# A change to a kernel

A Trainium2 kernel in Tile. Each change is traced through the code before it is run; then its result is given, and at the end why.

## The inputs

From the reference program:

~~~python
D_MODEL = 1024
BATCH = 1
SEQ = 512
DEPTH = 1
D_MIX = 2 * D_MODEL
D_CONV = D_MIX // 2
D_LRU = D_MIX - D_CONV
CONV_GROUPS = 8
LRU_HEADS = 8
LRU_HEAD_DIM = D_LRU // LRU_HEADS
CONV_KERNEL = 31
SHORT_CONV = 4
LRU_C = 8.0
D_IN = 3 * D_CONV + 2 * D_LRU
EPS = 1e-6
N_META = 16
GRID_W = 64
Q_BLOCK = 128
ROPE_THETA = 10000.0
MLA_HEADS = 4
Q_LORA = 256
KV_LORA = 128
NOPE_DIM = 128
ROPE_DIM = 64
V_DIM = 128
QK_DIM = NOPE_DIM + ROPE_DIM
GQA_HEADS = 4
GQA_KV_HEADS = 2
GQA_DIM = 128
AXIAL_HALF = GQA_DIM // 2
MLA_WIDTH = MLA_HEADS * V_DIM
GQA_WIDTH = GQA_HEADS * GQA_DIM
MIX_WIDTH = MLA_WIDTH + GQA_WIDTH
IN_SPLITS = (Q_LORA, KV_LORA, ROPE_DIM, GQA_HEADS * GQA_DIM, GQA_KV_HEADS * GQA_DIM, GQA_KV_HEADS * GQA_DIM)
IN_COLS = sum(IN_SPLITS)
IN_OFFSETS = tuple(int(o) for o in np.cumsum(IN_SPLITS)[:-1])
N_EXPERTS = 32
TOP_K = 4
D_FF = D_MODEL
SWIGLU_LIMIT = 7.0
SWIGLU_ALPHA = 1.702
RMS_EPS = 1e-6
LN_EPS = 1e-5
DEEPNORM_ALPHA = (2.0 * DEPTH) ** 0.25
def setup_inputs(seed=0):
    out = dict(first_inputs(seed))
    for name, value in second_inputs(seed + 1).items():
        if name != "x":
            out[name + "_2"] = value
    return out
def setup_inputs(seed=0):
    import zlib
    import numpy as np
    out = dict(_drawn_inputs(seed))
    spreads = {}
    factors = {'dw_b': 4.444,
     'cln_b': 6.888,
     'pw2_b': 3.803,
     'br': 8.0,
     'bi': 4.67,
     'g_q_a_2': 4.67,
     'g_q_gqa_2': 5.606,
     'g_k_gqa_2': 5.089,
     'b_router_2': 3.538,
     'b_gate_up_2': 8.0,
     'b_down_2': 6.41,
     'ln2_b_2': 2.853}
    for name, (base, spread) in spreads.items():
        noise = np.random.default_rng([zlib.crc32(name.encode()), seed]).standard_normal(out[name].shape)
        drawn = base * np.exp(spread * noise) if base else spread * noise
        out[name] = __import__('jax').numpy.asarray(drawn.astype(out[name].dtype))
    for name, factor in factors.items():
        out[name] = (out[name] * factor).astype(out[name].dtype)
    return out
~~~

## The kernel

This version passes the check below. Parts that the changes do not touch are left out, as marked.

~~~python
from contextlib import ExitStack
import numpy as np
import concourse.bass as bass
import concourse.tile as tile
from concourse import mybir
from concourse._compat import with_exitstack
F32 = mybir.dt.float32
F32R = mybir.dt.float32r
BF16 = mybir.dt.bfloat16
I32 = mybir.dt.int32
AF = mybir.ActivationFunctionType
OP = mybir.AluOpType
PSUM = bass.MemoryType.PSUM
DRAM = bass.MemoryType.DRAM
D = 1024
S = 512
NM = 16
NK = S + NM
HK = NK // 2
NE = 32
EPS = 1e-6
# ... lines 22 to 32 stand in the diff
    pos = np.concatenate([np.arange(NM, NK), np.arange(NM)]).astype(f)
    t = np.arange(S)
    row = np.concatenate([t // 64, np.full(NM, -1)]).astype(f)
    col = np.concatenate([t % 64, np.arange(NM)]).astype(f)
    def block(p):
        ang = (p[None, :] * inv[:, None]).astype(f)
        c, s = np.cos(ang).astype(f), np.sin(ang).astype(f)
        return np.concatenate([c, c]), np.concatenate([-s, s])
    cm, sm = block(pos)
    cr, sr = block(row)
    cc, sc = block(col)
# ... lines 44 to 57 left out
class Weights:
    def __init__(self, nc, pools, slots):
        self.nc, self.slots = nc, list(slots)
        self.parts = [(pools, f"wpart{i}") for i in range(2)]
        self.todo, self.raw, self.part = [], [], []
    def add(self, *loads, split=True, n=2048):
        self.todo.append((loads, split, n))
    def issue(self):
        if not self.todo:
            return
        loads, split, n = self.todo.pop(0)
        pool, tag = slot = self.slots.pop(0)
        t = pool.tile([128, 2048], F32, tag=tag, name="wraw", bufs=1)
        for view, src in loads:
            self.nc.sync.dma_start(out=view(t), in_=src)
        self.raw.append((t, split, n, slot))
# ... lines 74 to 76 left out
    def split(self):
        t, s, n, slot = self.raw.pop(0)
        if not s:
            self.part.append((t, slot))
            return
        self.slots.append(slot)
        pool, tag = slot = self.parts.pop(0)
        self.parts.append(slot)
# ... lines 85 to 87 left out
        self.nc.vector.tensor_tensor(out=lo[:, :n], in0=t[:, :n], in1=hi[:, :n].bitcast(F32), op=OP.subtract)
        self.part.append((hi, lo))
        self.issue()
    def release(self, slot):
        self.slots.append(slot)
        self.issue()
    def ahead(self, n):
        while len(self.part) < n and self.raw:
            self.split()
    def get(self, ahead=1):
        self.ahead(1 + ahead)
        return self.part.pop(0)
@with_exitstack
def block_kernel(ctx, tc, A, out, dbg=None, upto=99):
# ... lines 102 to 107 left out
    const = ctx.enter_context(tc.tile_pool(name="const", bufs=1))
    ps = ctx.enter_context(tc.tile_pool(name="ps", bufs=1, space=PSUM))
    dram = ctx.enter_context(tc.tile_pool(name="dram", bufs=1, space=DRAM))
    wp = ctx.enter_context(tc.tile_pool(name="wp", bufs=3))
    msch = ctx.enter_context(ExitStack())
    msch.enter_context(tc.manual_schedule())
    def psa(name="pa", shape=(128, 512)):
        return ps.tile(list(shape), F32, tag="a", name=name, bufs=4)
    def pss(name="pss"):
        return ps.tile([128, 2, 512], F32, tag="s", name=name, bufs=2)
# ... lines 118 to 122 left out
    def split(pl, src, shape, tag, bufs=None, hi_engine=None):
        hi = pl.tile(shape, F32R, tag=tag + "h", name=tag + "h", bufs=bufs)
        lo = pl.tile(shape, F32R, tag=tag + "l", name=tag + "l", bufs=bufs)
        split_to(hi, lo, src)
        return hi, lo
    def split_to(hi, lo, src):
        act.copy(out=hi, in_=src)
        dve.tensor_tensor(out=lo, in0=src, in1=hi.bitcast(F32), op=OP.subtract)
    def bcast(v, pl, tag, bufs=None):
        t = pl.tile([128, D], F32, tag=tag, name=tag, bufs=bufs)
        pool.dma_start(out=t, in_=bass.AP(tensor=v.tensor, offset=v.offset, ap=[[0, 128], [1, D]]))
        return t
    RAW, RAWX = 2, 6
    W = Weights(nc, wp, [(wp, f"wraw{i}") for i in range(RAW)])
    def flat(t):
        return t
    def k8(t, n=256):
        return t[:, :8 * n].rearrange("p (k n) -> p k n", k=8)
    def kn(k, n):
        return lambda t: t[:, :k * n].rearrange("p (k n) -> p k n", k=k)
    mod_w, w_in, w_out = A["mod_w"][0], A["w_in"][0], A["w_out"][0]
    def add_cols(w, c0, n=256):
        W.add((kn(8, n), w[:, c0:c0 + n].rearrange("(k p) n -> p k n", p=128)), n=8 * n)
    for c in range(8):
        W.add(*[(lambda t, q_=q_: k8(t)[:, :, 128 * q_:128 * q_ + 128],
                 w_in[:, 1024 * q_ + 128 * c:1024 * q_ + 128 * c + 128].rearrange("(k p) n -> p k n", p=128))
# ... lines 149 to 164 stand in the diff
    def cols_of(w, c0, n):
        return w[:, c0:c0 + n].rearrange("(k p) n -> p k n", p=128)
    W.add((lambda t: k8(t)[:, :, 0:192], cols_of(w_in2, 256, 192)),
          (lambda t: k8(t)[:, :, 192:256], cols_of(w_in2, 384, 64)))
    add_cols(w_in2, 960)
    add_cols(w_in2, 0)
    add_cols(w_in2, 448)
    add_cols(w_in2, 704)
    add_cols(w_in2, 1216)
    qb4 = w_qb.rearrange("(k p) (h n) -> k p h n", p=128, h=4)
    W.add(*[(lambda t, k=k: t[:, 768 * k:768 * k + 512].rearrange("p (h n) -> p h n", h=4), qb4[k][:, :, 0:128])
# ... lines 176 to 178 left out
    W.add((kn(1, 1024), w_kvb.rearrange("(k p) n -> p k n", p=128)), n=1024)
    b_gu, b_dn = A["b_gate_up_2"][0], A["b_down_2"][0]
    for src, n in ((b_gu, 2 * D), (b_dn, D)):
        W.add(*[(lambda t, q_=q_, n=n: t[32 * q_:32 * q_ + 32, 0:n], src) for q_ in range(2)], split=False)
    for hf in range(2):
        for g in range(2):
            W.add((kn(4, 512), w_o[512 * g:512 * g + 512, 512 * hf:512 * hf + 512]
                   .rearrange("(k p) n -> p k n", p=128)))
    w_gu, w_dn = A["w_gate_up_2"][0], A["w_down_2"][0]
    NI = NE + NXS
    G, DN = [(0, q_) for q_ in range(4)] + [(1, q_) for q_ in range(4)], [(2, q_) for q_ in range(4)]
# ... lines 190 to 192 left out
    def add_pass(n, of):
        for e, g, q_ in passes(n):
            gu, dn = of(e)
            w = dn if g == 2 else gu[:, 1024 * g:1024 * g + 1024]
            W.add((kn(2, 1024), w[256 * q_:256 * q_ + 256, :].rearrange("(k p) n -> p k n", p=128)))
# ... lines 198 to 200 left out
    pB = st.enter_context(tc.tile_pool(name="pB", bufs=1))
    px = pX.enter_context(tc.tile_pool(name="px", bufs=1))
    R = px.tile([128, 4, 128], F32, name="R")
    pool.memset(R, 0.0)
    x_in = A["x"][0]
    xt = [px.tile([128, D], F32, name=f"x{i}") for i in range(4)]
    for i in range(4):
        sp.dma_start(out=xt[i], in_=x_in[128 * i:128 * i + 128, :])
    mod_u = []
    for k in range(8):
# ... lines 211 to 234 stand in the diff
    dve.memset(eps[:, 1:2], LN_EPS)
    ones = const.tile([128, 128], F32, name="ones")
    dve.memset(ones, 1.0)
    inv1k = const.tile([128, 128], F32, name="inv1k")
    dve.memset(inv1k, 1.0 / D)
    nT = px.tile([128, 8, S], F32, name="nT")
    ss = const.tile([128, 64], F32, name="ss")
    for i in range(4):
        junk = px.tile([128, D], F32, tag="junk", name="junk", bufs=2)
# ... lines 244 to 251 stand in the diff
        pe.transpose(pt[:, 0:128], R[:, i, :], ident)
        act.copy(out=C[:, i, :], in_=pt[:, 0:128])
    def col(c0, n=1, t=0):
# ... lines 255 to 295 stand in the diff
    pX.close()
    pA = stA.enter_context(tc.tile_pool(name="pA", bufs=1))
    z, t_, q, po, tm = V[:, 5], V[:, 6], V[:, 7], V[:, 8], V[:, 9]
    dve.tensor_scalar(out=tm, in0=lam, scalar1=-1.0, scalar2=None, op0=OP.mult)
    dve.tensor_tensor(out=z, in0=lam, in1=tm, op=OP.min)
    act.activation(out=z, in_=z, func=AF.Exp)
    dve.tensor_scalar(out=po, in0=z, scalar1=2.0, scalar2=None, op0=OP.add)
    dve.reciprocal(out=po, in_=po)
    dve.tensor_tensor(out=t_, in0=z, in1=po, op=OP.mult)
    dve.tensor_tensor(out=q, in0=t_, in1=t_, op=OP.mult)
# ... lines 306 to 312 left out
    dve.tensor_scalar(out=cvec, in0=tm, scalar1=-LRU_C, scalar2=None, op0=OP.mult)
    dve.tensor_scalar(out=ncvec, in0=tm, scalar1=LRU_C, scalar2=None, op0=OP.mult)
    bg = []
    def drain(n):
        for _ in range(min(n, len(bg))):
            bg.pop(0)()
    def proj(o, w, m, xs, nk, n):
        (wh, wl) = w
        wv = [t[:, :nk * n].rearrange("p (k n) -> p k n", k=nk) for t in (wh, wl)]
        for k in range(nk):
            mm3(o, [t[:, k, 128 * m:128 * m + 128] for t in wv], [t[:, k, :] for t in xs], k == 0, k == nk - 1)
    acc = pA.tile([128, 8, S], F32, tag="acc", name="acc")
    scs = pA.tile([128, 8, S], F32, tag="scs", name="scs")
    r8 = pA.tile([128, 8, S], F32, tag="r8", name="r8")
    ylru = pA.tile([128, 8, S], F32, tag="ylru", name="ylru")
    VV = 13
    def vv(name):
# ... lines 330 to 349 stand in the diff
        proj(pcv, w, 0, (hh, hl), 8, 256)
        proj(pcg, w, 1, (hh, hl), 8, 256)
        sg = pA.tile([128, S], F32, tag="sg", name="sg", bufs=2)
# ... lines 353 to 362 stand in the diff
    lxb = pA.tile([128, 2, S + 4], F32, tag="lx", name="lx")
    def lru_in(p):
        wx = W.get(1)
        for m in range(2):
            c = 2 * p + m
# ... lines 368 to 374 stand in the diff
            drain(DR_LX)
            for j in range(3):
                dve.scalar_tensor_tensor(out=xs, in0=lx[:, j:j + S], scalar=sc_w[:, 8 * j + c:8 * j + c + 1], in1=xs,
# ... lines 378 to 385 stand in the diff
            mm3(pi, [t[:, 256 + 128 * (c % 2):384 + 128 * (c % 2)] for t in wri], xsp[c], True, True)
            ix = ixs[c] = vv("ixs")[:, 0:S]
            act.activation(out=r8[:, c, :], in_=pr, func=AF.Sigmoid, bias=br[:, c:c + 1])
# ... lines 389 to 397 stand in the diff
            act.activation(out=dst[:, c, :], in_=p_, func=AF.Silu)
# ... lines 399 to 460 stand in the diff
            c = 2 * i + m
            pp = psa("pp")
# ... lines 463 to 478 stand in the diff
    vec = pA.tile([128, 4, D], F32, tag="r8", name="vec")
    gb, fin, leg, leb = [vec[:, i, :] for i in range(4)]
    for t, v in ((gb, A["mod_b"][0, 2048:3072]), (fin, A["final_g"]), (leg, A["ln_emb_g_2"]), (leb, A["ln_emb_b_2"])):
        pool.dma_start(out=t, in_=bass.AP(tensor=v.tensor, offset=v.offset, ap=[[0, 128], [1, D]]))
    for hf in range(2):
        pg = pss("pg")[:, 0, :]
        pe.matmul(pg, ones, gacc[:, 512 * hf:512 * hf + 512], start=True, stop=True)
        dve.scalar_tensor_tensor(out=gb[:, 512 * hf:512 * hf + 512], in0=pg, scalar=1.0,
                                 in1=gb[:, 512 * hf:512 * hf + 512], op0=OP.add, op1=OP.add)
    pO = pA
    x2 = pB.tile([128, 4, D], F32, tag="hl", name="x2")
    pool.dma_start(out=x2, in_=x_in.rearrange("(i p) d -> p i d", p=128))
    yb = pA.tile([128, 4, 2, S], F32R, tag="scs", name="yb")
    def ln_stats(pl, src, n, dst, e):
        bs = pl.tile([128, 2, 6], F32, tag="bs", name="bs", bufs=2)
        for q_ in range(2):
            dve.bn_stats(out=bs[:n, q_, :], in_=src[:, 512 * q_:512 * q_ + 512])
        mv = pl.tile([128, 2], F32, tag="mv", name="mv", bufs=2)
        dve.bn_aggr(out=mv[:n], in_=bs[:n])
        act.activation(out=dst[:, 0:1], in_=mv[:n, 1:2], func=AF.Sqrt, bias=eps[:n, e:e + 1])
        dve.reciprocal(out=dst[:, 0:1], in_=dst[:, 0:1])
        dve.scalar_tensor_tensor(out=dst[:, 1:2], in0=mv[:n, 0:1], scalar=-1.0, in1=dst[:, 0:1],
# ... lines 501 to 504 left out
    hm = pB.tile([NM, D], F32, tag="hm", name="hm")
    pool.dma_start(out=hm, in_=A["meta_tokens_2"])
    ln_stats(pO, hm, NM, ss[0:NM, 16:18], 1)
    dve.tensor_scalar(out=hm, in0=hm, scalar1=ss[0:NM, 16:17], scalar2=ss[0:NM, 17:18], op0=OP.mult, op1=OP.add)
    affine(hm, NM, leg, leb)
    acc8 = [psa("po0"), psa("po1"), psa("po2"), psa("po3")]
    s2 = [pss("po4"), pss("po5")]
    po = [s2[0], s2[1], acc8[0:2], acc8[2:4]]
    def po_(i, hf):
        return po[i][:, hf, :] if i < 2 else po[i][hf]
    def yparts(u):
        ys = []
        for n in (2 * u, 2 * u + 1):
            src = yc[:, n, :] if n < 8 else ylru[:, n - 8, :]
            ys.append([yb[:, n % 4, 0, :], yb[:, n % 4, 1, :]])
            split_to(*ys[-1], src)
        return ys
    def out_mm(u, w, ys, i):
        for kk in range(2):
            for hf in range(2):
                mm3(po_(i, hf), [t[:, 128 * i:128 * i + 128] for t in ys[kk]],
                    [t[:, 1024 * kk + 512 * hf:1024 * kk + 512 * hf + 512] for t in w], u == 0 and kk == 0,
                    u == 7 and kk == 1)
    ys = yparts(0)
    for u in range(6):
        w = W.get(1)
# ... lines 531 to 534 left out
    w6, w7 = W.get(1), W.get(0)
    y7 = yparts(7)
    h = pB.tile([128, 4, D], F32, tag="hh", name="h")
    h_d = dram.tile([S, D], F32, name="h_d")
    def emb(i):
        hi_ = h[:, i, :]
        for hf in range(2):
            sl_ = slice(512 * hf, 512 * hf + 512)
            dve.tensor_tensor(out=h[:, i, sl_], in0=po_(i, hf), in1=gb[:, sl_], op=OP.mult)
        dve.tensor_tensor(out=hi_, in0=hi_, in1=x2[:, i, :], op=OP.add)
        junk = pA.tile([128, D], F32, tag="lx", name="junk2")
        act.activation(out=junk, in_=hi_, func=AF.Square, accum_out=ss[:, 20 + i:21 + i])
        act.activation(out=ss[:, 24 + i:25 + i], in_=ss[:, 20 + i:21 + i], func=AF.Sqrt, scale=1.0 / D, bias=eps[:, 0:1])
        dve.reciprocal(out=ss[:, 28 + i:29 + i], in_=ss[:, 24 + i:25 + i])
        dve.scalar_tensor_tensor(out=hi_, in0=hi_, scalar=ss[:, 28 + i:29 + i], in1=fin, op0=OP.mult, op1=OP.mult)
        dump(f"x1_{i}", hi_)
        st_ = ss[:, 32 + 2 * i:34 + 2 * i]
        ln_stats(pO, hi_, 128, st_, 1)
        act.activation(out=hi_, in_=hi_, func=AF.Identity, scale=st_[:, 0:1], bias=st_[:, 1:2])
# ... lines 554 to 565 left out
    scr = pB.tile([128, 8, S], F32, tag="hl", name="scr").rearrange("p a b -> p (a b)")
    rope = scr[:, 0:4 * NK].rearrange("p (t n) -> p t n", t=4)
    pool.dma_start(out=rope, in_=A["t_rope"])
# ... lines 569 to 573 left out
    for i in range(4):
        pt = pss("pth")
        for k in range(8):
            pe.transpose(pt[:, k // 4, 128 * (k % 4):128 * (k % 4) + 128], h[:, i, 128 * k:128 * k + 128], ident)
        src = pt.rearrange("p a (k n) -> p (a k) n", k=4)
        split_to(hT[0][:, :, 128 * i:128 * i + 128], hT[1][:, :, 128 * i:128 * i + 128], src)
    pt = psa("pthm")
    for k in range(8):
        pe.transpose(pt[:, 16 * k:16 * k + 16], hm[:, 128 * k:128 * k + 128], ident[0:NM, 0:NM])
    split_to(hT[0][:, :, S:], hT[1][:, :, S:], pt[:, 0:128].rearrange("p (k n) -> p k n", k=8))
    scr2 = pB.tile([128, 8, S], F32, tag="hh", name="scr2").rearrange("p a b -> p (a b)")
# ... lines 585 to 592 left out
    def zproj(w, n, cols, meta):
        wv = [t[:, :8 * n].rearrange("p (k n) -> p k n", k=8) for t in w]
        if meta:
            o = pss("pz")
            for q_ in range(2):
                for k in range(8):
                    mm3(o[:, q_, 0:HK], [cols(t[:, k, :]) for t in wv],
                        [t[:, k, HK * q_:HK * q_ + HK] for t in hT], k == 0, k == 7)
            return wide(o)
        o = psa("pz")
# ... lines 603 to 605 left out
    def cslice(c0):
        return lambda t: t[:, c0:c0 + 128]
    stat = const.tile([128, 2, 40], F32, name="stat")
    pool.memset(stat, 1.0)
    def colsum(pst, n0, sq, ntile):
        for i in range(ntile):
            m = 128 if i < 4 else NM
            pe.matmul(pst[0:m, 8 * i + n0:8 * i + n0 + 1], sq[:, 128 * i:128 * i + m], ones[:, 0:1],
                      start=True, stop=True)
    def swapped(parts, n):
        if n == S:
            o = psa("psw")
# ... lines 618 to 620 left out
        o = pss("psw")
        for q_ in range(2):
            sl_ = slice(HK * q_, HK * q_ + HK)
            pe.matmul(o[:, q_, 0:HK], permr, parts[0][:, sl_], start=True, stop=False)
            pe.matmul(o[:, q_, 0:HK], permr, parts[1][:, sl_], start=False, stop=True)
# ... lines 626 to 634 left out
    def normed(zc, n0, pst, n):
        o = pss("pbc")
        of = []
        for i in range(5):
            m = 128 if i < 4 else NM
            f0 = 128 * i
            while f0 < 128 * i + m:
                f1 = min(128 * i + m, HK if f0 < HK else NK)
                q_ = f0 // HK
                pe.matmul(o[:, q_, f0 - HK * q_:f1 - HK * q_],
                          stat[0:m, 1, 8 * i + n0:8 * i + n0 + 1].to_broadcast([m, 128]),
                          ident[0:m, f0 - 128 * i:f1 - 128 * i], start=True, stop=True)
                f0 = f1
        dve.tensor_tensor(out=w2(zc[:, 0:NK]), in0=w2(zc[:, 0:NK]), in1=wide(o), op=OP.mult)
    def stat_rsqrt(pst, c0, c1, ntile):
        for lo_, hi_, m in ((0, 4, 128), (4, 5, NM)):
            if lo_ >= ntile:
                continue
            src = pst[0:m, 8 * lo_:8 * hi_].rearrange("p (i c) -> p i c", c=8)[:, :, c0:c1]
            d0 = stat[0:m, 0, 8 * lo_:8 * hi_].rearrange("p (i c) -> p i c", c=8)[:, :, c0:c1]
            d1 = stat[0:m, 1, 8 * lo_:8 * hi_].rearrange("p (i c) -> p i c", c=8)[:, :, c0:c1]
            act.activation(out=d0, in_=src, func=AF.Sqrt, bias=eps[0:m, 0:1])
            dve.reciprocal(out=d1, in_=d0)
    def square(src, n, scale):
        t = tmp()
        act.activation(out=shp(t, n), in_=src, func=AF.Square, scale=scale)
        return t
    R128 = 128.0 ** -0.5
    pst = psa("pst")
    w = W.get(1)
    pk = zproj(w, 256, cslice(0), True)
    kvz = keep(0)
    act.activation(out=w2(kvz), in_=pk, func=AF.Copy, scale=g_kv_a)
# ... lines 668 to 671 left out
    w = W.get(1)
    kg = []
    for g in range(2):
        pk = zproj(w, 256, cslice(128 * g), True)
        t = keep(2 + g)
        act.activation(out=w2(t), in_=pk, func=AF.Copy, scale=g_k_g)
        colsum(pst, 1 + g, square(pk, NK, R128), 5)
        kg.append(t)
    stat_rsqrt(pst, 0, 3, 5)
    kr = split(p1, kpe, [128, NK], "kr")
    rotate(kpe, kr, NK, 0)
    split_to(kr[0], kr[1], kpe)
    normed(kvz, 0, None, NK)
    kvn = split(p1, kvz, [128, NK], "kvn")
    kgp = []
    for g in range(2):
        kp = split(pG, kg[g], [128, NK], f"kgp{g}")
        rotate(kg[g], kp, NK, 1)
        normed(kg[g], 1 + g, None, NK)
        split_to(kp[0], kp[1], kg[g])
        kgp.append(kp)
    pst = psa("pst2")
    w = W.get(1)
    qa = []
    for m in range(2):
        pq = zproj(w, 256, cslice(128 * m), False)
        t = tmp()
        act.activation(out=t[:, 0:S], in_=pq, func=AF.Copy, scale=g_q_a[:, m:m + 1])
        colsum(pst, m, square(pq, S, 1.0 / 16), 4)
        qa.append(split(p1, t[:, 0:S], [128, S], f"qa{m}"))
    qgp = []
    for u in range(2):
        w = W.get(1)
        for m in range(2):
# ... lines 706 to 708 left out
            act.activation(out=t, in_=pq, func=AF.Copy, scale=g_q_g)
            colsum(pst, 2 + hd, square(pq, S, R128), 4)
            qp = split(pG, t, [128, S], f"qg{hd}")
            rotate(t, qp, S, 1)
            split_to(qp[0], qp[1], t)
            qgp.append(qp)
# ... lines 715 to 720 left out
    act.activation(out=qst[:, :, 0:5], in_=qst[:, :, 0:5], func=AF.Sqrt, bias=eps[:, 0:1])
# ... lines 722 to 726 left out
    w = W.get(1)
    vg = [pG.tile([128, 5, 256], F32R, tag=t, name=t) for t in ("vgh", "vgl")]
    for i in range(5):
        m = 128 if i < 4 else NM
        pv = psa("pvg")
# ... lines 732 to 734 left out
        split_to(vg[0][0:m, i, :], vg[1][0:m, i, :], pv[0:m, 0:256])
    stH.close()
    wq = W.get(1)
    wqv = [t[:, 0:1536].rearrange("p (k n) -> p k n", k=2) for t in wq]
    qr = []
    for pair in range(2):
        pq = psa("pqr")
# ... lines 742 to 745 left out
        t2 = tmp()
        act.copy(out=t[:, 0:S], in_=pq)
        qp = split(p1, t[:, 0:S], [128, S], f"qr{pair}")
        sw = swapped(qp, S)
        dve.tensor_tensor(out=t2[:, 0:S], in0=sw, in1=rope[:, 1, 0:S], op=OP.mult)
        dve.tensor_tensor(out=t[:, 0:S], in0=t[:, 0:S], in1=rope[:, 0, 0:S], op=OP.mult)
        dve.tensor_tensor(out=t[:, 0:S], in0=t[:, 0:S], in1=t2[:, 0:S], op=OP.add)
        split_to(qp[0], qp[1], t[:, 0:S])
        qr.append(qp)
    pP = st1.enter_context(tc.tile_pool(name="pP", bufs=1, side="right"))
    o = pB.tile([128, 8, S], F32, tag="hl", name="o")
    pso = psa("pso")
    P = {}
    def scores(hd, parts, sc):
        for i in range(4):
            s_ = pss("psc")
            for q_ in range(2):
                kk = slice(HK * q_, HK * q_ + HK)
                for n, (qp, kp, p0_, p1_) in enumerate(parts):
                    mm3(s_[:, q_, 0:HK], [t[p0_:p1_, 128 * i:128 * i + 128] for t in qp],
# ... lines 766 to 770 left out
            act.activation(out=w2(pp), in_=wide(s_), func=AF.Exp, scale=qst[:, i, sc:sc + 1], bias=mx[:, 1:2],
# ... lines 772 to 775 left out
    def values(hd, v, c0):
        po_ = psa("pov")
        for kt in range(5):
            m = 128 if kt < 4 else NM
            pt = psa("ptp")
            for i in range(4):
                pe.transpose(pt[0:m, 128 * i:128 * i + 128], P[hd, i][:, 128 * kt:128 * kt + m], ident)
            th = pP.tile([128, S], F32R, tag="PTh", name="PTh", bufs=3)
            tl = pP.tile([128, S], F32R, tag="PTl", name="PTl", bufs=3)
            split_to(th[0:m], tl[0:m], pt[0:m])
            mm3(po_, [t[0:m, kt, c0:c0 + 128] for t in v], [th[0:m], tl[0:m]], kt == 0, kt == 4)
        sq = pP.tile([128, S], F32, tag="osq", name="osq", bufs=1)
        act.activation(out=sq, in_=po_, func=AF.Square, scale=512.0 ** -0.5)
        dve.tensor_scalar(out=o[:, hd, :], in0=po_, scalar1=g_o[:, hd:hd + 1], scalar2=None, op0=OP.mult)
        for i in range(4):
            pe.matmul(pso[:, 8 * i + hd:8 * i + hd + 1], sq[:, 128 * i:128 * i + 128], ones[:, 0:1],
# ... lines 792 to 796 left out
    pM = st1.enter_context(tc.tile_pool(name="pM", bufs=1))
    wkv = [t[:, 0:1024] for t in W.get(0)]
    vm = [pM.tile([128, 5, S], F32R, tag=t, name=t) for t in ("vmh", "vml")]
    for i in range(5):
        m = 128 if i < 4 else NM
        pv = psa("pvm")
        mm3(pv[0:m], [t[:, 128 * i:128 * i + m] for t in kvn],
            [t.rearrange("p (h n) -> p h n", h=4)[:, :, 128:256] for t in wkv], True, True)
        split_to(vm[0][0:m, i, :], vm[1][0:m, i, :], pv[0:m])
    for hd in range(4):
        pq = psa("pqn")
        for k in range(2):
            mm3(pq, [t[:, k, 128 * hd:128 * hd + 128] for t in wqv], qa[k], k == 0, k == 1)
        qn = split(pM, pq, [128, S], "qn", bufs=2)
        pk = pss("pkn")
        for q_ in range(2):
            mm3(pk[:, q_, 0:HK], [t[:, 256 * hd:256 * hd + 128] for t in wkv],
                [t[:, HK * q_:HK * q_ + HK] for t in kvn], True, True)
        kn_ = [pM.tile([128, NK], F32R, tag=t, name=t, bufs=2) for t in ("knh", "knl")]
        act.copy(out=w2(kn_[0]), in_=wide(pk))
        dve.tensor_tensor(out=w2(kn_[1]), in0=wide(pk), in1=w2(kn_[0]).bitcast(F32), op=OP.subtract)
# ... lines 818 to 825 left out
    act.activation(out=rst, in_=rst, func=AF.Sqrt, bias=eps[:, 0:1])
    dve.reciprocal(out=rst, in_=rst)
    st1.close()
    h1_d = dram.tile([S, D], F32, name="h1_d")
    acc_d = dram.tile([S, D], F32, name="acc_d")
# ... lines 831 to 833 left out
    l1g = bcast(A["ln1_g_2"], pC, "l1g")
    l1b = bcast(A["ln1_b_2"], pC, "l1b")
    rw = pC.tile([128, 8, NE], F32, tag="rw", name="rw")
    pool.dma_start(out=rw, in_=A["w_router_2"][0].rearrange("(k p) e -> p k e", p=128))
    rb = pC.tile([128, NE], F32, tag="rb", name="rb")
    v_ = A["b_router_2"]
    pool.dma_start(out=rb, in_=bass.AP(tensor=v_.tensor, offset=v_.offset, ap=[[0, 128], [1, NE]]))
    hr = pB.tile([128, 4, D], F32, tag="hh", name="hr")
    pool.dma_start(out=hr, in_=h_d.rearrange("(i p) d -> p i d", p=128))
    bgu = pK.tile([64, 2 * D], F32R, tag="bgu", name="bgu")
    bdn = pK.tile([64, D], F32R, tag="bdn", name="bdn")
    for dst, n in ((bgu, 2 * D), (bdn, D)):
        bt, slot = W.get(0)
# ... lines 847 to 871 left out
    def norm1(i):
        hi_ = hr[:, i, :]
        st_ = ss[:, 40 + 2 * i:42 + 2 * i]
# ... lines 875 to 889 left out
        h2 = pB.tile([128, D], F32, tag="hm", name="h2")
        act.activation(out=h2, in_=hi_, func=AF.Copy, scale=ALPHA)
        pool.dma_start(out=acc_d[128 * i:128 * i + 128, :], in_=h2)
    for hf in range(2):
        sl_ = slice(512 * hf, 512 * hf + 512)
# ... lines 895 to 1014 left out
    pM = stM.enter_context(tc.tile_pool(name="pM2", bufs=1))
# ... lines 1016 to 1032 left out
    def swiglu(pg, ac):
        v2 = pg.rearrange("p a (n two) -> p a n two", two=2)
        sg = pM.tile([128, 2, 256], F32, tag="sg", name="sg", bufs=2)
# ... lines 1036 to 1092 left out
            it["at"] = [pM.tile([128, 8, 128], F32R, tag=t, name=t) for t in ("ath", "atl")]
# ... lines 1094 to 1112 left out
    before = {0: [], 1: [(at_parts, -1, 2), (at_parts, -1, 3)], 2: [(place, 2)], 4: [(finish, -1), (gather, 2)],
              5: [(xparts, 1)], 6: [(glu, 0, 0)], 9: [(at_parts, 0, 0), (at_parts, 0, 1)], 10: [(glu, 0, 1)]}
# ... lines 1115 to 1125 left out
    for n in range(NI + 1):
# ... lines 1127 to 1137 left out
        for p, (e, g, q_) in zip(where, passes(n)):
# ... lines 1139 to 1141 left out
            if q_ == 0:
                bias = bgu[:, 1024 * g:1024 * g + 1024] if g < 2 else bdn
                acc = pss("pg")
# ... lines 1145 to 1147 left out
            acc, src = it["acc"][g], it["xp"] if g < 2 else it["at"]
            for k in range(2):
                sh, sl_ = [t[:, 2 * q_ + k, :] for t in src]
# ... lines 1151 to 1215 left out
    for i in range(4):
        st_ = ss[:, 48 + 2 * i:50 + 2 * i]
# ... lines 1218 to 1243 left out
~~~

## The check

Each version is built for the chip and then run in the instruction-level simulator with its race detector on. The run must end, and the outputs must be finite and agree with the reference within bounds. A version can fail by a data race, a semaphore race, a deadlock, NaN or inf, wrong values, a read of memory that it has not written, or a refusal by the build. The simulator fills memory that was never written with NaN and refuses most reads of bytes that still belong to an earlier tile. Tile gives a tile its slot at its first write; tiles of one tag take their slots in the order in which the code first writes them, while other ready work may be reordered; a deadlock over slots is found when the kernel is built. The race detector takes semaphore waits and drains, with what follows from them, as order. Queue order serves between TensorE's matmuls and transposes, except in the row-tile case below; on another engine it does not order a compute instruction's write after an earlier compute instruction's read, whatever the distance. It also counts as data races, when nothing orders them, two engines on one PSUM bank and 32-partition quadrant, reads included; two matmuls from different row tiles of one tiling mode into one bank and quadrant; and two Pool instructions in which different Q7 cores both read or both write the same 16 partitions, the cores being counted from each operand's start partition. A wait on an engine's compute instruction covers its earlier compute instructions. Most reads of SBUF or PSUM bytes last written under another tensor's name are refused, padding included.

## Change 1, to the kernel above

~~~diff
--- before.py
+++ after.py
@@ -22,11 +22,11 @@
 LN_EPS = 1e-5
 ALPHA = 2.0 ** 0.25
 LRU_C = 8.0
-PE_TAPS = 4
+POOL_CONV = (0, 2, 4)
 BIG = 1024.0
 NROW = 4 * S
 NXS = 2
-DR_V, DR_LX, DR_G, DR_S = 16, 2, 2, 6
+DR_V, DR_LX, DR_G, DR_S = 11, 1, 0, 5
 def _tables():
     f = np.float32
     inv = (f(10000.0) ** (-np.arange(0, 64, 2, dtype=f) / f(64))).astype(f)
@@ -149,16 +149,16 @@
                 for q_ in range(2)])
     def add_gates(i):
         W.add(*[(lambda t, q_=q_: t[:, 256 * q_:256 * q_ + 256].rearrange("p (h e) -> p h e", h=2),
-                 A[w][0, 2 * i:2 * i + 2].rearrange("h p e -> p h e")) for q_, w in enumerate(("wr", "wi"))], n=512)
+                 A[w][0, 2 * i:2 * i + 2].rearrange("h p e -> p h e")) for q_, w in enumerate(("wr", "wi"))], split=False)
     for i in range(4):
         add_cols(w_in, 3072 + 256 * i)
         add_cols(w_in, 2048 + 256 * i)
         add_gates(i)
     for i in range(4):
         add_cols(w_in, 4096 + 256 * i)
+        W.add((kn(2, 1024), mod_w[256 * i:256 * i + 256, 2048:3072].rearrange("(k p) n -> p k n", p=128)), split=False)
     for i in range(4):
         add_cols(A["pw2_w"][0], 256 * i)
-        W.add((kn(2, 1024), mod_w[256 * i:256 * i + 256, 2048:3072].rearrange("(k p) n -> p k n", p=128)), split=False)
     for i in range(8):
         W.add((kn(2, 1024), w_out[256 * i:256 * i + 256, :].rearrange("(k p) n -> p k n", p=128)))
     w_in2, w_qb, w_kvb, w_o = A["w_in_2"][0], A["w_q_b_2"][0], A["w_kv_b_2"][0], A["w_o_2"][0]
@@ -211,24 +211,25 @@
         t = px.tile([128, 2048], F32, tag="mraw", name="mraw", bufs=6)
         sp.dma_start(out=t, in_=mod_w[128 * k:128 * k + 128, 0:2048])
         mod_u.append(t)
-    def row_load(i, r0, src, eng=act):
-        eng.dma_start(out=R[r0:r0 + src.shape[0], i, :], in_=src)
-    row_load(3, 0, A["c"][0].rearrange("(r p) -> r p", p=128))
+    Rc = px.tile([8, 128], F32, name="Rc")
+    act.dma_start(out=Rc, in_=A["c"][0].rearrange("(r p) -> r p", p=128))
     sq5 = const.tile([128, 5, 128], F32, name="sq5")
     act.dma_start(out=sq5, in_=A["t_sq"])
     ident = sq5[:, 0, :]
+    def row_load(i, r0, src):
+        pool.dma_start(out=R[r0:r0 + src.shape[0], i, :], in_=src)
     for r0, name in ((0, "norm_g"), (8, "mod_b"), (32, "dw_b"), (40, "cln_g"), (48, "cln_b"), (56, "pw2_b"),
                      (64, "sc_b"), (72, "br"), (80, "bi"), (88, "lam")):
-        row_load(0, r0, A[name][0].rearrange("(r p) -> r p", p=128), act if r0 < 32 else pool)
-    row_load(0, 96, A["sc_w"][0].rearrange("j (r p) -> (j r) p", p=128), pool)
+        row_load(0, r0, A[name][0].rearrange("(r p) -> r p", p=128))
+    row_load(0, 96, A["sc_w"][0].rearrange("j (r p) -> (j r) p", p=128))
     dw = A["dw_w"][0].rearrange("j (r p) -> (j r) p", p=128)
-    row_load(1, 0, dw[0:128], pool)
-    row_load(2, 0, dw[128:248], pool)
-    row_load(3, 8, A["g_q_a_2"][0].rearrange("(r p) -> r p", p=128), pool)
+    row_load(1, 0, dw[0:128])
+    row_load(2, 0, dw[128:248])
+    row_load(3, 8, A["g_q_a_2"][0].rearrange("(r p) -> r p", p=128))
     for r0, name in ((10, "g_kv_a_2"), (11, "g_q_gqa_2"), (12, "g_k_gqa_2")):
-        row_load(3, r0, A[name], pool)
+        row_load(3, r0, A[name])
     for r0, name in ((13, "g_o_mla_2"), (17, "g_o_gqa_2")):
-        row_load(3, r0, A[name][0].rearrange("(r p) -> r p", p=128), pool)
+        row_load(3, r0, A[name][0].rearrange("(r p) -> r p", p=128))
     W.prefetch()
     eps = const.tile([128, 2], F32, name="eps")
     dve.memset(eps[:, 0:1], EPS)
@@ -244,8 +245,6 @@
         act.activation(out=junk, in_=xt[i], func=AF.Square, accum_out=ss[:, i:i + 1])
     act.activation(out=ss[:, 4:8], in_=ss[:, 0:4], func=AF.Sqrt, scale=1.0 / D, bias=eps[:, 0:1])
     dve.reciprocal(out=ss[:, 8:12], in_=ss[:, 4:8])
-    for i in range(4):
-        dve.tensor_scalar(out=xt[i], in0=xt[i], scalar1=ss[:, 8 + i:9 + i], scalar2=None, op0=OP.mult)
     C = const.tile([128, 4, 128], F32, name="C")
     def columns(i):
         pt = psa("ptr")
@@ -255,41 +254,53 @@
         return C[:, t, c0:c0 + n]
     norm_g, mod_b, dw_b, cln_g, cln_b = col(0, 8), col(8, 24), col(32, 8), col(40, 8), col(48, 8)
     pw2_b, sc_b, br, bi, lam, sc_w = col(56, 8), col(64, 8), col(72, 8), col(80, 8), col(88, 8), col(96, 32)
-    c_col, g_q_a, g_kv_a, g_q_g, g_k_g = col(0, 8, 3), col(8, 2, 3), col(10, 1, 3), col(11, 1, 3), col(12, 1, 3)
+    g_q_a, g_kv_a, g_q_g, g_k_g = col(8, 2, 3), col(10, 1, 3), col(11, 1, 3), col(12, 1, 3)
     g_o = col(13, 8, 3)
     def dw_col(j, c):
         n = 8 * j + c
         return C[:, 1 + n // 128, n % 128:n % 128 + 1]
-    columns(3)
     V = const.tile([128, 12, 8], F32, name="V")
     ca, sA, sB, cvec, ncvec = V[:, 0], V[:, 1], V[:, 2], V[:, 3], V[:, 4]
-    act.activation(out=ca, in_=c_col, func=AF.Silu)
+    ptc = psa("ptc")
+    pe.transpose(ptc[:, 0:8], Rc, ident[0:8, 0:8])
+    act.activation(out=ca, in_=ptc[:, 0:8], func=AF.Silu)
+    macc = px.tile([128, 2048], F32, name="macc")
+    def mod_add(k, c0, c1):
+        if k == 0:
+            dve.tensor_scalar(out=macc[:, c0:c1], in0=mod_u[k][:, c0:c1], scalar1=ca[:, 0:1], scalar2=None, op0=OP.mult)
+        else:
+            dve.scalar_tensor_tensor(out=macc[:, c0:c1], in0=mod_u[k][:, c0:c1], scalar=ca[:, k:k + 1],
+                                     in1=macc[:, c0:c1], op0=OP.mult, op1=OP.add)
+    for k in range(6):
+        mod_add(k, 0, 2048)
+    for i in range(4):
+        dve.tensor_scalar(out=xt[i], in0=xt[i], scalar1=ss[:, 8 + i:9 + i], scalar2=None, op0=OP.mult)
     for k in range(8):
         pt = psa("ptx")
         for i in range(4):
             pe.transpose(pt[:, 128 * i:128 * i + 128], xt[i][:, 128 * k:128 * k + 128], ident)
         act.copy(out=nT[:, k, :], in_=pt)
-    for i in range(3):
+    for i in range(4):
         columns(i)
-    macc = px.tile([128, 2048], F32, name="macc")
-    dve.tensor_scalar(out=macc, in0=mod_u[0], scalar1=ca[:, 0:1], scalar2=None, op0=OP.mult)
-    for k in range(1, 7):
-        dve.scalar_tensor_tensor(out=macc, in0=mod_u[k], scalar=ca[:, k:k + 1], in1=macc, op0=OP.mult, op1=OP.add)
+    mod_add(6, 0, 2048)
     pm = psa("pm")
-    for m in range(16):
-        sl_ = slice(128 * m, 128 * m + 128)
-        pe.matmul(pm[:, m:m + 1], macc[:, sl_], ones[:, 0:1], start=True, stop=False)
-        pe.matmul(pm[:, m:m + 1], mod_u[7][:, sl_], ca[:, 7:8], start=False, stop=True)
+    for hf in range(2):
+        mod_add(7, 1024 * hf, 1024 * hf + 1024)
+        for m in range(8 * hf, 8 * hf + 8):
+            pe.matmul(pm[:, m:m + 1], macc[:, 128 * m:128 * m + 128], ones[:, 0:1], start=True, stop=True)
     dve.tensor_tensor(out=sB, in0=pm[:, 0:8], in1=mod_b[:, 0:8], op=OP.add)
     dve.tensor_tensor(out=sA, in0=pm[:, 8:16], in1=mod_b[:, 8:16], op=OP.add)
     dve.scalar_tensor_tensor(out=sA, in0=sA, scalar=1.0, in1=norm_g, op0=OP.add, op1=OP.mult)
     hh = pB.tile([128, 8, S], F32R, tag="hh", name="hh")
     hl = pB.tile([128, 8, S], F32R, tag="hl", name="hl")
     for k in range(8):
-        dve.tensor_scalar(out=nT[:, k, :], in0=nT[:, k, :], scalar1=sA[:, k:k + 1], scalar2=sB[:, k:k + 1],
-                          op0=OP.mult, op1=OP.add)
+        if k % 2:
+            act.activation(out=nT[:, k, :], in_=nT[:, k, :], func=AF.Identity, scale=sA[:, k:k + 1], bias=sB[:, k:k + 1])
+        else:
+            dve.tensor_scalar(out=nT[:, k, :], in0=nT[:, k, :], scalar1=sA[:, k:k + 1], scalar2=sB[:, k:k + 1],
+                              op0=OP.mult, op1=OP.add)
         split_to(hh[:, k, :], hl[:, k, :], nT[:, k, :])
-        if k == 1:
+        if k == 2:
             W.ahead(1)
     for k in range(8):
         dump(f"hT{k}", nT[:, k, :])
@@ -330,20 +341,26 @@
         return pA.tile([128, S + 32], F32, tag="vv", name=name, bufs=VV)
     vt = {}
     def conv31(c):
-        v = vt[c]
-        n0 = 31 - PE_TAPS
-        pc = pss("pc")[:, 0, :]
-        for n, j in enumerate(range(n0, 31)):
-            dg = pA.tile([128, 128], F32, tag="dg", name="dg", bufs=2)
-            act.activation(out=dg, in_=ident, func=AF.Copy, scale=dw_col(j, c))
-            pe.matmul(pc, dg, v[:, j:j + S], start=(n == 0), stop=(j == 30))
-        act.activation(out=acc[:, c, :], in_=pc, func=AF.Identity, bias=dw_b[:, c:c + 1])
+        v, st_ = vt[c], {}
+        def start():
+            st_["o"] = acc[:, c, :] if c in POOL_CONV else pss("pc")[:, 0, :]
+            act.activation(out=st_["o"], in_=v[:, 30:30 + S], func=AF.Identity, scale=dw_col(30, c),
+                           bias=dw_b[:, c:c + 1])
         def tap(j):
-            def go():
-                dve.scalar_tensor_tensor(out=acc[:, c, :], in0=v[:, j:j + S], scalar=dw_col(j, c), in1=acc[:, c, :],
-                                         op0=OP.mult, op1=OP.add)
-            return go
-        bg.extend(tap(j) for j in range(n0))
+            if c in POOL_CONV:
+                pr_ = pA.tile([128, S], F32, tag="prod", name="prod", bufs=2)
+                pool.tensor_scalar(out=pr_, in0=v[:, j:j + S], scalar1=dw_col(j, c), scalar2=0.0, op0=OP.mult, op1=OP.add)
+                pool.tensor_tensor(out=st_["o"], in0=st_["o"], in1=pr_, op=OP.add)
+                return
+            dve.scalar_tensor_tensor(out=acc[:, c, :] if j == 29 else st_["o"], in0=v[:, j:j + S], scalar=dw_col(j, c),
+                                     in1=st_["o"], op0=OP.mult, op1=OP.add)
+        if c in POOL_CONV:
+            start()
+            for j in range(30):
+                tap(j)
+        else:
+            bg.append(start)
+            bg.extend((lambda j=j: tap(j)) for j in range(30))
     for c in range(8):
         w = W.get(1)
         pcv, pcg = psa("pcv"), psa("pcg")
@@ -353,10 +370,9 @@
         act.activation(out=sg, in_=pcg, func=AF.Sigmoid)
         drain(DR_V)
         v = vt[c] = vv("v")
-        pool.memset(v[:, 0:30], 0.0)
+        dve.memset(v[:, 0:30], 0.0)
         dve.tensor_tensor(out=v[:, 30:30 + S], in0=pcv, in1=sg, op=OP.mult)
-        if c:
-            conv31(c - 1)
+        conv31(c)
     for c in range(8):
         dump(f"v{c}", vt[c][:, 30:30 + S])
     xs_, xsp, ixs = {}, {}, {}
@@ -368,7 +384,7 @@
             plx = psa("plx")
             proj(plx, wx, m, (hh, hl), 8, 256)
             lx = lxb[:, m, 0:S + 3]
-            pool.memset(lx[:, 0:3], 0.0)
+            dve.memset(lx[:, 0:3], 0.0)
             xs = pA.tile([128, S], F32, tag="xs", name="xs", bufs=2)
             act.copy(out=lx[:, 3:], in_=plx)
             act.activation(out=xs, in_=plx, func=AF.Identity, scale=sc_w[:, 24 + c:25 + c], bias=sc_b[:, c:c + 1])
@@ -378,8 +394,16 @@
                                          op0=OP.mult, op1=OP.add)
             xs_[c] = xs
             xsp[c] = split(pA, xs, [128, S], "xsp", bufs=2)
+    gw = []
+    def gate_weights():
+        t, slot = W.get(0)
+        g = pB.tile([128, 2, 512], F32R, tag="hm", name="gw")
+        split_to(g[:, 0, :], g[:, 1, :], t[:, 0:512])
+        W.release(slot)
+        W.ahead(1)
+        gw.append((g[:, 0, :], g[:, 1, :]))
     def lru_gates(p):
-        wri = W.get(1)
+        wri = gw.pop(0)
         for c in (2 * p, 2 * p + 1):
             pr, pi = psa("pr"), psa("pi")
             mm3(pr, [t[:, 128 * (c % 2):128 * (c % 2) + 128] for t in wri], xsp[c], True, True)
@@ -389,9 +413,40 @@
             act.activation(out=ix, in_=pi, func=AF.Sigmoid, bias=bi[:, c:c + 1])
             drain(DR_G)
             dve.tensor_tensor(out=ix, in0=ix, in1=xs_[c], op=OP.mult)
-    def silu_proj(dst, i, mid=None):
+    t2 = {}
+    def lru_a(cs):
+        for c in cs:
+            t2[c] = vv("t2")[:, 0:S]
+            act.activation(out=t2[c], in_=r8[:, c, :], func=AF.Tanh, scale=ncvec[:, c:c + 1])
+            act.activation(out=r8[:, c, :], in_=r8[:, c, :], func=AF.Exp, scale=cvec[:, c:c + 1])
+            sqa = pA.tile([128, S], F32, tag="sg", name="sqa", bufs=2)
+            act.activation(out=sqa, in_=r8[:, c, :], func=AF.Square)
+            dve.scalar_tensor_tensor(out=t2[c], in0=sqa, scalar=1.0, in1=t2[c], op0=OP.add, op1=OP.mult)
+    def lru_b(cs):
+        for c in cs:
+            act.activation(out=t2[c], in_=t2[c], func=AF.Sqrt)
+        for c in cs:
+            dve.tensor_tensor(out=ixs[c], in0=ixs[c], in1=t2[c], op=OP.mult)
+            dve.tensor_tensor_scan(out=t2[c], data0=r8[:, c, :], data1=ixs[c], initial=0.0, op0=OP.mult, op1=OP.add)
+    def lru_y(cs):
+        for c in cs:
+            dve.tensor_tensor(out=ylru[:, c, :], in0=t2[c], in1=ylru[:, c, :], op=OP.mult)
+    gacc = pA.tile([128, 2, S + 4], F32, tag="lx", name="gacc").rearrange("p a b -> p (a b)")[:, 0:D]
+    def gate_acc(i):
+        wg, slot = W.get(0)
+        for k in (2 * i, 2 * i + 1):
+            wk = wg[:, 1024 * (k % 2):1024 * (k % 2) + 1024]
+            if k == 0:
+                dve.tensor_scalar(out=gacc, in0=wk, scalar1=ca[:, 0:1], scalar2=None, op0=OP.mult)
+            else:
+                dve.scalar_tensor_tensor(out=gacc, in0=wk, scalar=ca[:, k:k + 1], in1=gacc, op0=OP.mult, op1=OP.add)
+        W.release(slot)
+        W.ahead(1)
+    def silu_proj(dst, i, mid=None, beside=None):
         w = W.get(1)
         for m in range(2):
+            if m:
+                beside()
             c = 2 * i + m
             p_ = psa("pcs")
             proj(p_, w, m, (hh, hl), 8, 256)
@@ -399,62 +454,58 @@
             drain(DR_S)
             if mid:
                 mid(m)
-    pmu = [None]
-    def mean(c):
-        if c == 0:
-            pmu[0] = pss("pmu")[:, 0, :]
-        pe.matmul(pmu[0], inv1k, acc[:, c, :], start=(c == 0), stop=(c == 7))
     for i in range(4):
         lru_in(i)
-        if i == 0:
-            conv31(7)
-        silu_proj(scs, i)
+        silu_proj(scs, i, beside=gate_weights)
         lru_gates(i)
-    for i in range(3):
-        silu_proj(ylru, i)
+    lru_a(range(4))
+    silu_proj(ylru, 0, beside=lambda: gate_acc(0))
+    lru_b(range(4))
+    silu_proj(ylru, 1, beside=lambda: gate_acc(1))
+    lru_y(range(4))
     drain(1000)
-    silu_proj(ylru, 3, lambda m: [mean(c) for c in ((0, 1, 2, 3, 4, 5) if m == 0 else (6, 7))])
     for c in range(8):
         dump(f"acc{c}", acc[:, c, :])
-    pst_ = psa("pvar")
+    pmu = pss("pmu")[:, 0, :]
     for c in range(8):
-        dve.tensor_tensor(out=acc[:, c, :], in0=pmu[0], in1=acc[:, c, :], op=OP.subtract)
-        sqt = pA.tile([128, S], F32, tag="sg", name="sqt", bufs=2)
-        act.activation(out=sqt, in_=acc[:, c, :], func=AF.Square)
+        pe.matmul(pmu, inv1k, acc[:, c, :], start=(c == 0), stop=(c == 7))
+    sq8 = {}
+    def centre(c):
+        dve.tensor_tensor(out=acc[:, c, :], in0=pmu, in1=acc[:, c, :], op=OP.subtract)
+        sq8[c] = vv("sqt")[:, 0:S]
+        act.activation(out=sq8[c], in_=acc[:, c, :], func=AF.Square)
+    silu_proj(ylru, 2, lambda m: [centre(c) for c in range(4 * m, 4 * m + 4)], lambda: gate_acc(2))
+    pst_ = pss("pvar")[:, 0, :]
+    for c in range(8):
         for i in range(4):
-            pe.matmul(pst_[:, 8 * i + c:8 * i + c + 1], sqt[:, 128 * i:128 * i + 128], inv1k[:, 0:1], start=True, stop=True)
+            pe.matmul(pst_[:, 8 * i + c:8 * i + c + 1], sq8[c][:, 128 * i:128 * i + 128], inv1k[:, 0:1],
+                      start=True, stop=True)
     cst = const.tile([128, 2, 4], F32, name="cst")
     dve.tensor_reduce(out=cst[:, 0, :], in_=pst_[:, 0:32].rearrange("p (i c) -> p i c", c=8),
                       axis=mybir.AxisListType.X, op=OP.add)
     act.activation(out=cst[:, 1, :], in_=cst[:, 0, :], func=AF.Sqrt, bias=eps[:, 0:1])
     dve.reciprocal(out=cst[:, 1, :], in_=cst[:, 1, :])
-    prs = psa("prs")
-    for i in range(4):
-        pe.matmul(prs[:, 128 * i:128 * i + 128], cst[:, 1, i:i + 1].to_broadcast([128, 128]), ident, start=True, stop=True)
     ncg = V[:, 10]
     dve.tensor_scalar(out=ncg, in0=cln_g, scalar1=-1.0, scalar2=None, op0=OP.mult)
+    prs = pss("prs")[:, 0, :]
+    def normal(c):
+        dve.tensor_tensor(out=acc[:, c, :], in0=acc[:, c, :], in1=prs, op=OP.mult)
+        act.activation(out=acc[:, c, :], in_=acc[:, c, :], func=AF.Silu, scale=ncg[:, c:c + 1], bias=cln_b[:, c:c + 1])
+    def spread(m):
+        if m == 0:
+            for i in range(4):
+                pe.matmul(prs[:, 128 * i:128 * i + 128], cst[:, 1, i:i + 1].to_broadcast([128, 128]), ident,
+                          start=True, stop=True)
+            for c in range(8):
+                normal(c)
+    silu_proj(ylru, 3, spread, lambda: gate_acc(3))
+    lru_a(range(4, 8))
     ch = pB.tile([128, 8, S], F32R, tag="hh", name="ch")
     cl = pB.tile([128, 8, S], F32R, tag="hl", name="cl")
+    W.ahead(1)
     for c in range(8):
-        dve.tensor_tensor(out=acc[:, c, :], in0=acc[:, c, :], in1=prs, op=OP.mult)
-        act.activation(out=acc[:, c, :], in_=acc[:, c, :], func=AF.Silu, scale=ncg[:, c:c + 1], bias=cln_b[:, c:c + 1])
         split_to(ch[:, c, :], cl[:, c, :], acc[:, c, :])
-    def lru(cs):
-        t2 = {}
-        for c in cs:
-            t2[c] = vv("t2")[:, 0:S]
-            act.activation(out=t2[c], in_=r8[:, c, :], func=AF.Tanh, scale=ncvec[:, c:c + 1])
-            act.activation(out=r8[:, c, :], in_=r8[:, c, :], func=AF.Exp, scale=cvec[:, c:c + 1])
-            sqa = pA.tile([128, S], F32, tag="sg", name="sqa", bufs=2)
-            act.activation(out=sqa, in_=r8[:, c, :], func=AF.Square)
-            dve.scalar_tensor_tensor(out=t2[c], in0=sqa, scalar=1.0, in1=t2[c], op0=OP.add, op1=OP.mult)
-        for c in cs:
-            act.activation(out=t2[c], in_=t2[c], func=AF.Sqrt)
-            dve.tensor_tensor(out=ixs[c], in0=ixs[c], in1=t2[c], op=OP.mult)
-            dve.tensor_tensor_scan(out=t2[c], data0=r8[:, c, :], data1=ixs[c], initial=0.0, op0=OP.mult, op1=OP.add)
-            dve.tensor_tensor(out=ylru[:, c, :], in0=t2[c], in1=ylru[:, c, :], op=OP.mult)
     yc = pA.tile([128, 8, S], F32, tag="acc", name="yc")
-    gacc = pB.tile([128, D], F32, tag="hm", name="gacc")
     for i in range(4):
         w = W.get(1)
         for m in range(2):
@@ -463,16 +514,9 @@
             proj(pp, w, m, (ch, cl), 8, 256)
             dve.scalar_tensor_tensor(out=yc[:, c, :], in0=pp, scalar=pw2_b[:, c:c + 1], in1=scs[:, c, :],
                                      op0=OP.add, op1=OP.mult)
-        wg, slot = W.get(1)
-        for k in (2 * i, 2 * i + 1):
-            wk = wg[:, 1024 * (k % 2):1024 * (k % 2) + 1024]
-            if k == 0:
-                dve.tensor_scalar(out=gacc, in0=wk, scalar1=ca[:, 0:1], scalar2=None, op0=OP.mult)
-            else:
-                dve.scalar_tensor_tensor(out=gacc, in0=wk, scalar=ca[:, k:k + 1], in1=gacc, op0=OP.mult, op1=OP.add)
-        W.release(slot)
-        if i in (0, 2):
-            lru(range(2 * i, 2 * i + 4))
+        if i == 0:
+            lru_b(range(4, 8))
+            lru_y(range(4, 8))
     for c in range(8):
         dump(f"yc{c}", yc[:, c, :])
         dump(f"ylru{c}", ylru[:, c, :])
~~~

### Trace

1. Hunks in order.
 - Constants: `PE_TAPS` goes, `POOL_CONV = (0, 2, 4)` comes, and the drains become 11, 1, 0, 5.
 - Weight list: gates become `split=False`, and each `mod_w` gate load moves behind its ylru load.
 - Row loads: `c` gets its own tile `Rc`, and the others go through Pool.
 - Modulation: `macc` runs over k=0..7, with `ptc` in tag "a".
 - nT: odd k goes to ACT.
 - conv31: all 31 taps run off the PE, using tag "prod" or one `pss` tile, with deferred starts and taps in `bg`.
 - Memsets move from Pool to DVE.
 - `gate_weights` uses pB tag "hm". `gacc` moves to pA tag "lx".
 - `lru` is cut into `lru_a`, `lru_b`, `lru_y`, and called earlier.
 - The layer norm spreads over the ylru projections; `sqt` moves to tag "vv".

2. Does `Rc` meet the transpose? `pe.transpose(ptc[:, 0:8], Rc, ident[0:8, 0:8])` takes [8,128] to [128,8]. The DMA writes all of `Rc`, and `sq5` carries `ident`. Rows 0..7 of R's tile 3 stay zero from `pool.memset(R, 0.0)`, and `c_col` is gone. No unwritten byte is read.

3. Is the modulation sum whole? k=0..5 run early, 6 later, and 7 in halves 0:1024 and 1024:2048, each ahead of its eight matmuls. Every matmul has start and stop both true in its own column, so a cleared bit harms no sum. Odd k on ACT computes the same scale and bias.

4. Do the weights come out in list order? At `silu_proj(scs, 0)`, `W.get(1)` pops scs with the unsplit gates next. At m=1, `gate_weights` does `W.get(0)`, pops (t, slot), splits columns 0:512, releases and splits the next lx. That lx goes to the part slot whose old lx has already been used. With raw slots A and B: gates in B, lx' in A; the release issues scs' into B; splitting lx' issues gates' into A. `lru_in(1)` then splits scs', and `silu_proj(scs, 1)` takes gates'. For ylru the list alternates ylru and gate, and the last `gate_acc(3)` splits the first pw2. Order and slots agree.

5. Tags "hm" and "lx": each gw is read by `lru_gates(i)` before the next gw is written. `gacc` is first written in `gate_acc(0)`, after the last read of `lxb` in `lru_in(3)`, and its columns 0:1024 are all written at k=0. Its last read is the `pg` matmul, before "junk2". These rotate cleanly.

6. Convolution values: `start` writes tap 30 plus bias, and taps 0..29 add. For DVE channels the partial stays in PSUM, and j == 29 writes `acc[:, c, :]`. Each instruction has one PSUM input, which the Trainium skill's PSUM page allows. Pool channels touch SBUF only: v, prod, acc. `bg` runs channel after channel, so at most one "pc" tile is open; `pmu` comes after `drain(1000)`. The values hold.

7. Space: pA is 65536 for four big tiles, 28288 for vv (13 × 2176), lx 4128, sg 4096, xs 4096, xsp 8192, prod 4096, and about 192 for statistics: 118624. pB is 36864. wp, if its parts have one buffer each, is 49152. The printed const tiles come to about 6656. The sum is 211296 against about 208 KiB. The parts' tile lines and some const tiles are left out, so the printed lines show no overflow, only a narrow margin.

8. Tag "vv" has `VV = 13`, unchanged. Who holds slots when `lru_a(range(4))` runs? First, `bg`. Channels 1, 3, 5, 6, 7 add 31 entries each, 155 in all.
 - c=1: drains an empty list, then adds 31.
 - c=2: 20 left. c=3: 9, then 40. c=4: 29. c=5: 18, then 49. c=6: 38, then 69. c=7: 58, then 89.
 - Consumed: 66, that is channels 1 and 3 (62) and four entries of channel 5.

9. Next the LRU loop. `lru_in` drains DR_LX=1 twice, `silu_proj` drains DR_S=5 twice, and `lru_gates` drains 0: 12 per i. After i=0, 78 are consumed; i=1, 90; i=2, 102; i=3, 114. Channel 5 ends at 93, channel 6 would end at 124, channel 7 at 155. So v6 still has ten taps to issue and v7 has all 31 entries.

10. Live "vv" tiles then: v6 and v7 (2), and `ixs` 0..7 (8), since `ixs[c]` is next read in `lru_b`. That is 10. `lru_a` writes t2[0], t2[1], t2[2]: 13. Each t2 is read again in `lru_b` and `lru_y`, so none is freed. t2[3], first written by `act.activation(out=t2[c], ... func=AF.Tanh ...)`, is the 14th.

11. Can a slot come free before that write? The earliest candidate is v6, whose last ten taps are issued by `drain(DR_S)` inside `silu_proj(ylru, 0, ...)`, which is called after `lru_a(range(4))`. On DVE, `dve.scalar_tensor_tensor(out=t2[c], in0=sqa, ...)` for c=3 stands ahead of those taps and waits for the Tanh of c=3. The Tanh waits for v6's release, the release for the taps, and the taps for the DVE queue. That closes a cycle.

12. Did the old order have it? Old `bg` had 27 entries per channel, and `drain(1000)` ran before any `lru` call. Old t2 therefore met no v: 8 ixs + 4 t2 = 12, within 13. Moving `lru_a` ahead of the final drain takes that room away.

13. Could the build move v6's taps ahead? Other ready work may be reordered in Tile generally, but the kernel enters `tc.manual_schedule()`, which suggests the written order is kept. If the taps did move, the cycle would open; this is the main doubt.

14. Later vv demand: after `lru_y(range(4))` and `drain(1000)`, ixs 4..7 and eight `sqt` make 12. Then t2 4..7 with ixs 4..7 make 8. Neither exceeds 13.

15. Layer norm: `pmu` is read by `centre` for all eight channels before `pst_`; `pst_` columns 0:32 are all written; `prs` is filled in `spread(0)` before `normal`. Sign and scale match through `ncg`. Nothing further appears.

16. Weighing: values, weight order and the other tags hold. The one fault is the 14th live "vv" tile against 13 slots. In written order it is certain and is found when the kernel is built. The forecast is a deadlock over the slots of tag "vv" at the Tanh of c=3.

Verdict before the run: it deadlocks (chance of passing: 19 in 100).

### Result

The version deadlocked.

~~~text
DeadlockException: Deadlock detected!
Tile vec_2578 (needed by I-2579, InstDMACopy from kernel.py::526) is waiting for a slot of tag 'r8' of pool 'pA' (bufs=1); all of that tag's slots are held by r8_313.
Tile wraw_1922 (needed by I-1923, InstDMACopy from kernel.py::72) is waiting for a slot of tag 'wraw1' of pool 'wp' (bufs=1); all of that tag's slots are held by wraw_1802.
Tile t2_1883 (needed by I-1884, InstActivation from kernel.py::420) is waiting for a slot of tag 'vv' of pool 'pA' (bufs=13); all of that tag's slots are held by ixs_1315, ixs_1327, ixs_1493, ixs_1505, ixs_1672, ixs_1684, ixs_1849, ixs_1861, t2_1865, t2_1871, t2_1877, v_1074, v_1148.
If the tiles on a line above must be live at the same time, raise bufs= for their tag or give some of them another tag.
  line 1284, in kernel: with tile.TileContext(nc) as tc:
~~~

## Trying a fix

Steps 8 to 11 found this fault: t2_1883 is the fourth t2, and the 13 holders are eight ixs, three t2, and two v, channels 6 and 7. Ten channel 6 taps must precede `lru_a(range(4))`; a fourteenth buffer exceeds step 7's total.

~~~diff
--- before.py
+++ after.py
@@ -459,4 +459,5 @@
         silu_proj(scs, i, beside=gate_weights)
         lru_gates(i)
+    drain(len(bg) - 31)
     lru_a(range(4))
     silu_proj(ylru, 0, beside=lambda: gate_acc(0))
~~~

At that point `bg` holds 41 entries, so ten are issued and only channel 7 keeps its 31. Then v7, eight ixs and four t2 fill exactly 13 slots, and the Tanh waits only for taps already ahead on DVE. No tile is added. The vec and wraw waits should clear, since their holders are read behind the stuck t2. The remaining risk is a later fault that the deadlock hid, such as a race. Chance of passing: 82 in 100.

The patched version passed the check.

The run confirms that the build finds an order once ten more taps precede `lru_a(range(4))`; the patched version was not run on a chip. The patch cures the fault and gives up the place of those ten taps behind `lru_a`. "exceeds step 7's total" holds under that step's guess at left-out lines. "waits only for taps" fits the slot alone: the Tanh also reads `r8[:, c, :]`, which the Sigmoid writes.

## Why change 1 failed

A first write waits while all slots of its tag are held, as the message shows. A slot is free only once the last access to its tile, read or write, has run, and a reader kept in `bg` takes its place in the program order only where a `drain` issues it, here behind the write that waits for the slot. The kernel before the change ran `drain(1000)` before any `lru` call, so no v was live there and 8 `ixs` with 4 t2 fitted.

On a chip. The build stops while the instructions are being ordered, so no program exists and nothing reaches a chip.

The trace in hindsight. Steps 8 to 11 decided it, and they hold. The doubt of step 13, that the build could move v6's taps ahead, is settled by the first run: the cycle was not resolved that way. Step 7 assumed one buffer each for parts whose lines are left out, and step 13 inferred the kept order from `tc.manual_schedule()`. Step 14's later counts were reached only by the patched version, which passed.

To carry over. When deferred work holds slots of a tag and a new consumer of that tag is moved ahead of the final drain, count the entries drained by that point and add the tiles still live to the new ones, against the tag's slot count.
